# A change to a kernel

A Trainium2 kernel in raw Bass. Each change is traced through the code before it is run; then its result is given, and at the end why.

## The inputs

From the reference program:

~~~python
D_MODEL = 1024
BATCH = 1
SEQ = 1024
DEPTH = 1
CTX_LEN = 256
GRID_W = 64
D_MIX = D_MODEL
D_GMLP = D_MIX // 2
G_A = 4
GA_DIM = D_GMLP // G_A
CHUNK_A = 2 * GRID_W
D_MLSTM = D_MIX - D_GMLP
H_B = 4
HV = D_MLSTM // H_B
HK = HV // 2
D_QK = H_B * HK
CONV_W = 3
CHUNK_B = 128
N_GATES = 4 * H_B
D_IN = 2 * D_GMLP + 2 * D_QK + 2 * D_MLSTM + N_GATES
D_FF = 4 * D_MODEL
ALPHA = (2 * DEPTH) ** 0.25
BETA = (8 * DEPTH) ** -0.25
LN_EPS = 1e-5
_first_inputs = first_inputs
_narrow_inputs = first_inputs
DEPTH_2 = 2
HEAD_DIM = 64
ROT_DIM = HEAD_DIM // 4
ROPE_THETA = 500000.0
BLOCK = 128
NORM_EPS = 1e-6
RWKV_HEADS = 6
RWKV_WIDTH = RWKV_HEADS * HEAD_DIM
DECAY_RANK = 64
ICL_RANK = 64
GN_EPS = 64e-5
DECAY_SCALE = math.exp(-0.5)
DSA_HEADS = 4
DSA_WIDTH = DSA_HEADS * HEAD_DIM
IDX_HEADS = 8
IDX_DIM = 32
IDX_ROT_DIM = IDX_DIM // 4
DSA_TOPK = 256
DIL_WINDOWS = (128, 512, 2048)
DIL_RATES = (1, 4, 16)
DIL_GROUPS = 3
DIL_HEADS_PER_GROUP = 2
PLE_DIM = 256
def setup_inputs(seed=0):
    out = dict(first_inputs(seed))
    for name, value in second_inputs(seed + 1).items():
        if name != "x":
            out[name + "_2"] = value
    return out
def setup_inputs(seed=0):
    import zlib
    import numpy as np
    out = dict(_drawn_inputs(seed))
    spreads = {}
    factors = {'norm_g_2': 8.0,
     'rwkv_w_up_2': 200.0,
     'rwkv_a0_2': 8.0,
     'rwkv_a_up_2': 4.734,
     'rwkv_k_k_2': 200.0,
     'rwkv_k_a_2': 8.0,
     'rwkv_r_k_2': 5.496,
     'rwkv_ln_g_2': 200.0,
     'rwkv_ln_b_2': 200.0,
     'ple_norm_g_2': 200.0,
     'p_2': 57.995,
     'rwkv_w0_2': 39.774,
     'ple_w_gate_2': 64.0,
     'ple_w_proj_2': 58.278}
    for name, (base, spread) in spreads.items():
        noise = np.random.default_rng([zlib.crc32(name.encode()), seed]).standard_normal(out[name].shape)
        drawn = base * np.exp(spread * noise) if base else spread * noise
        out[name] = __import__('jax').numpy.asarray(drawn.astype(out[name].dtype))
    for name, factor in factors.items():
        out[name] = (out[name] * factor).astype(out[name].dtype)
    return out
~~~

## The kernel

This version passes the check below. Parts that the changes do not touch are left out, as marked.

~~~python
from collections import Counter
from contextlib import ExitStack
import math
import numpy as np
from itertools import chain, islice
import concourse.bass as bass
from concourse import mybir
F32 = mybir.dt.float32
U8 = mybir.dt.uint8
BF16 = mybir.dt.bfloat16
ALU = mybir.AluOpType
ACT = mybir.ActivationFunctionType
X = mybir.AxisListType.X
P = 128
D = 1024
KC = D // P
SEQ = 1024
CTX = 256
NT = SEQ // P
NTC = CTX // P
DMA = 16
COL = 512
# ... lines 23 to 33 left out
START = 0
ROOM = 10368
def carve(room, at, shape):
    n = math.prod(shape)
    v = room[:, at:at + n]
    names = "abcdef"[:len(shape)]
    if len(shape) == 1:
        return v
    return v.rearrange(f"p ({' '.join(names)}) -> p {' '.join(names)}", **dict(zip(names, shape)))
class Phase:
# ... lines 44 to 60 left out
    def sb(self, name, shape, dt=F32):
        return self.stack.enter_context(self.nc.sbuf_tensor(f"{self.name}_{name}", shape, dt))
    def ps(self, name, shape, dt=F32):
        return self.stack.enter_context(self.nc.psum_tensor(f"{self.name}_{name}", shape, dt))
    def sem(self, name):
        s = self.numbers.enter_context(self.nc.semaphore(f"{self.name}_{name}"))
        self.sems.append(s)
        return s
# ... lines 69 to 73 left out
    def __exit__(self, *a):
        if a[0] is None:
            nums = sorted(s.num for s in self.sems)
            first = 0
            for i, n in enumerate(nums):
                if i + 1 == len(nums) or nums[i + 1] != n + 1:
                    self.nc.sync.sem_clear(range(nums[first], n + 1))
                    first = i + 1
# ... lines 82 to 85 left out
        self.eng, self.sem, self.base, self.k, self.n = eng, sem, trip * per_trip, 0, per_trip
# ... lines 87 to 113 left out
def front(nc, A, hT, hC, W):
    NA, NCH, G = NT + NTC, 4, 4
    HK = KC // 2
    with Phase(nc, "front") as ph:
# ... lines 118 to 126 left out
        acc = ph.ps("acc", [P, 2, COL])
# ... lines 128 to 130 left out
        (cond_in, const_in, bias_in, padded, cond_silu, step, ada_made, part_out, cols_made, mod_ready, var_ready, sd_ready, normed, turned, placed) = (
            ph.sem(n) for n in names.split())
# ... lines 133 to 141 left out
        with ph.block() as block:
            @block.sync
            def _(sp):
                def rows(n):
# ... lines 146 to 286 left out
def mlstm_in(nc, A, S, hT, hC, WO):
# ... lines 288 to 292 left out
    CHUNKS = ZIN_CHUNKS
# ... lines 294 to 304 left out
    with Phase(nc, "zin") as ph:
# ... lines 306 to 319 left out
        acc = ph.ps("acc", [P, 2, COL])
# ... lines 321 to 336 left out
        N_CONST = 10
# ... lines 338 to 340 left out
        with ph.block() as block:
# ... lines 342 to 405 left out
            def _(pe):
# ... lines 407 to 441 left out
                def first(j):
# ... lines 443 to 458 left out
                def second(j):
# ... lines 460 to 717 left out
    at = ROW_LAT + MID_ORDER[n] * P
    sp.dma_start(M["uv"][n % 3], S["z1"][at:at + P, 0:1024].rearrange("p (a n) -> p a n", a=2)).then_inc(M["z_in"][n % 3], DMA)
def mid_load_o(sp, S, M, n):
    at = ROW_LAT + MID_ORDER[n] * P
# ... lines 722 to 734 left out
        ins = dve.bn_stats(st[:, j, q, :], M["H"][:, MID_ORDER[n], 0, q * P:(q + 1) * P])
    s(ins)
    for q in range(5):
        ins = dve.bn_aggr(mv[:, j, q, :], st[:, j, q, :])
# ... lines 739 to 748 left out
    s(dve.tensor_tensor(v, v, M["rows"][:, 0, :], ALU.mult))
    dve.tensor_tensor(v, v, M["rows"][:, 1, :], ALU.add).then_inc(M["vn_ready"], 1)
# ... lines 751 to 757 left out
    act.activation(v, v, ACT.Identity, scale=sd[:, j, 4:5], bias=nb[:, j, 4:5]).then_inc(M["vn_scaled"], 1)
    for q in range(4):
        h = M["H"][:, MID_ORDER[n], 0, q * P:(q + 1) * P]
        ins = act.activation(h, h, ACT.Identity, scale=sd[:, j, q:q + 1], bias=nb[:, j, q:q + 1])
    ins.then_inc(M["hs_scaled"], 1)
    yield
N_MID_CONST = 10
# ... lines 765 to 767 left out
def mlstm_chain(nc, A, S, M, F, hT, wt):
# ... lines 769 to 774 left out
    with Phase(nc, "chain") as ph:
        own = ph.sb("own", [P, NS_, H_B, VA])
        nums = [carve(M["pair"], 0, [2, NJ, VA]), ph.sb("num", [P, 2, NJ, VA])]
# ... lines 778 to 789 left out
        acc = ph.ps("acc", [P, 2, COL])
# ... lines 791 to 796 left out
        with ph.block() as block:
# ... lines 798 to 923 left out
            def _(act):
                def second(i):
# ... lines 926 to 944 left out
                for i in range(NT):
# ... lines 946 to 948 left out
                    for d in range(2):
                        act.wait_ge(inter_made, START + 2 * i + d + 1)
                        for hd in range(H_B):
                            m = 4 * d + hd
                            ins = act.activation(t[:, i % 2, m, :], inter[:, (2 * i + d) % 3, hd % 2, (hd // 2) * VA:(hd // 2 + 1) * VA], ACT.Copy,
                                                 scale=e[:, i, 1, m:m + 1])
# ... lines 955 to 961 left out
                first = mid_groups(act, M, 0)
# ... lines 963 to 1003 left out
def mid(nc, A, S, ph, W, M, F, hT, Z):
    row = lambda q: S["mod"][0, q * D:(q + 1) * D]
    NG = G_A
    ident, wsT, bs, rows, big, scale, shift, H, const_in = (M[n] for n in "ident wsT bs rows big scale shift H const_in".split())
# ... lines 1008 to 1017 left out
    tr, wo = ph.ps("tr", [P, 2, COL]), ph.ps("wo", [P, 2, 2, COL])
# ... lines 1019 to 1021 left out
        ph.sem(n) for n in "gstep mstep dstep scale_ready o_ready mixed_ready y_ready".split())
    names = "turned taken_a taken_v wo_made summed var1 sd1 nb1 scaled1 x1_ready var2 sd2r nbr2 xn_ready".split()
    turned, taken_a, taken_v, wo_made, summed, var1, sd1, nb1, scaled1, x1_ready, var2, sd2r, nbr2, xn_ready = (ph.sem(n) for n in names)
    N_CONST = N_MID_CONST
    group = lambda q: slice(q * P, (q + 1) * P)
# ... lines 1027 to 1034 left out
    with ph.block() as block:
# ... lines 1036 to 1091 left out
        def _(dve):
# ... lines 1093 to 1101 left out
            def gains(n):
                mid_gains(dve, s, M, n)
# ... lines 1104 to 1114 left out
            def residual(n):
                k = n % 3
                dve.wait_ge(x_in[k], START + (n // 3 + 1) * DMA)
                if n >= 3:
                    dve.wait_ge(stored[k], START + n // 3 * DMA)
                    dve.wait_ge(xn_ready, START + n - 2)
                for c in range(2):
                    at = slice(c * COL, (c + 1) * COL)
                    dve.wait_ge(wo_made, START + 2 * n + c + 1)
                    s(dve.scalar_tensor_tensor(t[k][:, at], x[:, k, at], ALPHA, wo[:, n % 2, c, :], ALU.mult, ALU.add))
                dve.sem_inc(summed, 1)
                if n == DONE:
                    return
                if n >= 1:
                    dve.wait_ge(scaled1, START + n)
                moments(t[k], 0, var1)
# ... lines 1131 to 1136 left out
            def slope(n, q, root, ready):
                dve.wait_ge(root, START + n + 1)
                s(dve.reciprocal(sd2[:, q:q + 1], sd2[:, q:q + 1]))
                dve.scalar_tensor_tensor(nb2[:, q:q + 1], mv2[:, q, 0:1], -1.0, sd2[:, q:q + 1], ALU.mult, ALU.mult).then_inc(ready, 1)
            def second(n):
# ... lines 1142 to 1242 left out
        def _(pe):
# ... lines 1244 to 1250 left out
            def turn(kind, n):
                k = turn_index(kind, n)
                pe.wait_ge(y_ready if kind == 1 else xn_ready, START + n + 1)
                if k >= 1:
                    pe.wait_ge(taken_a, START + k)
                    pe.wait_ge(taken_v, START + k)
                src = y if kind == 1 else xn
                for q in range(KC):
                    mm = pe.transpose(tr[:, q // 4, group(q % 4)], src[:, n % 2, group(q)], ident[:, :])
                mm.then_inc(turned, 1)
            def product(n, c):
                k = turn_index(1, n)
                pe.wait_ge(taken_a, START + k + 1)
# ... lines 1264 to 1269 left out
            pe.wait_ge(const_in, START + N_CONST * DMA)
# ... lines 1271 to 1273 left out
            for p in range(NT + 2):
# ... lines 1275 to 1278 left out
                if 0 <= p - 2 < DONE:
                    turn(2, p - 2)
                if p < NT:
                    product(p, 1)
                if p + 1 < NT:
                    turn(1, p + 1)
def mlp(nc, A, S, F, hT, Z):
    FB = D_FF // P
    HF = FB // 2
    HT = NT // 2
    QT = HT * P // 2
    row = lambda q: S["mod"][0, q * D:(q + 1) * D]
    group = lambda q: slice(q * P, (q + 1) * P)
    rounds = []
    for half in range(2):
        rounds += [("up", half, 0, q) for q in range(HF)]
        rounds += [("down", half, pair, q) for pair in range(2) for q in range(HF)]
    NR = len(rounds)
    first_of = lambda kind, half, pair=0: rounds.index((kind, half, pair, 0))
    up_index = lambda v: rounds[v][1] * HF + rounds[v][3]
    pass_index = lambda v: 2 * rounds[v][1] + rounds[v][2]
    B1, B2, B3, B4, B5, B6, B7 = 0, 5, 3, 6, 2, 1, 4
    TURN = 7
    with Phase(nc, "mlp") as ph:
        aT = ph.sb("aT", [P, FB, HT * P])
        w = carve(Z["room"], 0, [2, KC * COL])
        v, x15 = carve(Z["room"], 8 * D, [2, COL]), carve(Z["room"], 9 * D, [2, COL])
        sums = ph.sb("sums", [P, 2, 3, COL])
        asums = ph.sb("asums", [P, 2, 3, P])
        tsums = carve(F["big"], 0, [3, KC // 2, QT])
        b1 = ph.sb("b1", [P, FB])
        rows = ph.sb("rows", [P, 4, D])
        scale = ph.sb("scale", [P, KC])
        x, t, xn = ph.sb("x", [P, 2, D]), [F["big"][:, 3 * D:4 * D], F["last"][:, 0:D]], ph.sb("xn", [P, D])
        st, mv, sd, nb = ph.sb("st", [P, 2, 2, 6]), ph.sb("mv", [P, 2, 2]), ph.sb("sd", [P, 2]), ph.sb("nb", [P, 2])
        ss = ph.sb("ss", [P, NT])
        ident = ph.sb("ident", [P, P])
        bk = ph.ps("bk", [P, 8, COL])
        const_in, b1_in, w_in, x_in, stored = ph.sem("const_in"), ph.sem("b1_in"), Z["mlp_w"], *([ph.sem(f"{n}{j}") for j in range(2)] for n in ("x_in", "stored"))
        names = "done summed tsummed part copied vready squared pair_made pair_copied pair_summed dstep astep step".split()
        done, summed, tsummed, part, copied, vready, squared, pair_made, pair_copied, pair_summed, dstep, astep, step = (ph.sem(n) for n in names)
        names = "b_ready xg_ready gated t_ready var1 sd1 nb1 centered x2_ready sq var2 sd2 rs2 xn_ready turned taken_a taken_v".split()
# ... lines 1321 to 1326 stand in the diff
        LO, HI = slice(0, KC // 2), slice(KC // 2, KC)
        tok = lambda half, j: slice((2 * half + j) * QT, (2 * half + j + 1) * QT)
        def w_up(n):
            a = w[:, n // 2 % 2, :].rearrange("p (k s n) -> p k s n", k=KC, s=2)
            c = group(n % 2)
# ... lines 1332 to 1335 left out
        def a_down(n):
            pair, q = rounds[n][2:]
            return aT[:, q, group(2 * pair)], aT[:, HF + q, group(2 * pair)], aT[:, q, group(2 * pair + 1)], aT[:, HF + q, group(2 * pair + 1)]
        w_sum = lambda n, j: sums[:, n % 2, j, :].rearrange("p (k c) -> p k c", k=KC // 2)
# ... lines 1340 to 1348 stand in the diff
                def weights(i):
                    kind, half, pair, q = rounds[2 * i]
                    if i >= 2:
                        sp.wait_ge(done, START + 2 * (i - 1))
                    if kind == "up":
# ... lines 1354 to 1364 left out
                def store(n):
                    sp.wait_ge(x2_ready, START + n + 1)
# ... lines 1367 to 1370 left out
                sp.dma_start(ident[:, :], A["ident"]).then_inc(const_in, DMA)
# ... lines 1372 to 1378 stand in the diff
                        sp.wait_ge(fin_x1, START + 1)
# ... lines 1380 to 1382 left out
                    if i in stores:
                        g = stores.index(i)
# ... lines 1385 to 1394 left out
            def _(gp):
                gp.wait_ge(fin_in, START + 2 * DMA)
                gp.wait_ge(fin_centered, START + 1)
# ... lines 1398 to 1409 stand in the diff
                def s(ins):
# ... lines 1411 to 1417 left out
                def token_sums(half):
                    b11, b12, b21, b22 = hT[:, LO, tok(half, 0)], hT[:, LO, tok(half, 1)], hT[:, HI, tok(half, 0)], hT[:, HI, tok(half, 1)]
                    dve.wait_ge(done, START + first_of("down", 0))
# ... lines 1421 to 1478 left out
                def combine_pass(g):
# ... lines 1480 to 1491 left out
                    dve.tensor_tensor(t[0][:, hi], c1, bk[:, B6, :], ALU.add).then_inc(pair_summed, 1)
                    dve.wait_ge(pair_made, at + 4)
                    dve.tensor_tensor(t[0][:, lo], c1, bk[:, B2, :], ALU.add).then_inc(pair_summed, 1)
                    dve.wait_ge(pair_made, at + 5)
                    dve.wait_ge(pair_summed, at + 1)
                    dve.tensor_tensor(t[1][:, hi], t[0][:, hi], bk[:, B7, :], ALU.add).then_inc(pair_summed, 1)
                    dve.wait_ge(pair_made, at + 6)
                    dve.wait_ge(pair_summed, at + 3)
                    dve.tensor_tensor(t[1][:, lo], t[1][:, hi], bk[:, B4, :], ALU.add).then_inc(pair_summed, 1)
                    dve.wait_ge(pair_copied, START + 2 * g + 2)
                    dve.tensor_tensor(t[0][:, hi], t[0][:, hi], c5, ALU.add).then_inc(pair_summed, 1)
                    dve.wait_ge(pair_made, at + 7)
                    dve.wait_ge(pair_summed, at + 5)
                    dve.tensor_tensor(t[0][:, hi], t[0][:, hi], bk[:, B3, :], ALU.add).then_inc(pair_summed, 1)
                    dve.tensor_tensor(t[1][:, hi], t[1][:, hi], c5, ALU.add).then_inc(pair_summed, 1)
                def weighted(n):
                    j = n % 2
                    dve.wait_ge(x_in[j], START + (n // 2 + 1) * DMA)
                    dve.scalar_tensor_tensor(x[:, j, :], x[:, j, :], ALPHA, rows[:, 1, :], ALU.mult, ALU.add).then_inc(xg_ready, 1)
                def residual(n):
                    j = n % 2
                    dve.wait_ge(pair_summed, START + 7 * (n // 2 + 1))
                    dve.tensor_tensor(t[j][:, :], t[j][:, :], rows[:, 0, :], ALU.mult).then_inc(gated, 1)
                    dve.wait_ge(gated, START + n + 1)
                    dve.wait_ge(xg_ready, START + n + 1)
                    dve.tensor_tensor(t[j][:, :], t[j][:, :], x[:, j, :], ALU.add).then_inc(t_ready, 1)
                    yield
                    dve.wait_ge(t_ready, START + n + 1)
                    if n >= 2:
                        dve.wait_ge(centered, START + n - 1)
                    for c in range(2):
                        ins = dve.bn_stats(st[:, j, c, :], t[j][:, c * COL:(c + 1) * COL])
                    s(ins)
                    s(dve.bn_aggr(mv[:, j, :], st[:, j, :, :]))
                    dve.tensor_scalar(sd[:, j:j + 1], mv[:, j, 1:2], LN_EPS, None, ALU.add).then_inc(var1, 1)
                    yield
                    dve.wait_ge(sd1, START + n + 1)
# ... lines 1529 to 1534 stand in the diff
                def slope(n):
                    dve.wait_ge(sd2, START + n + 1)
                    dve.reciprocal(ss[:, n:n + 1], ss[:, n:n + 1]).then_inc(rs2, 1)
# ... lines 1538 to 1544 stand in the diff
                        dve.wait_ge(fin_x1, START + 1)
                    for c in range(2):
# ... lines 1547 to 1559 left out
                first, second = iter(()), iter(())
                for n in range(NR):
# ... lines 1562 to 1569 left out
                    if n == first_of("down", 0) + 6:
                        token_sums(1)
                        dve.wait_ge(const_in, START + N_CONST * DMA)
# ... lines 1573 to 1576 left out
                    for m in (0, 2, 4):
                        k = n - after[m]
                        if k == 0:
                            first, second = residual(m), residual(m + 1)
                            next(first, None)
                        if k == 1:
                            next(second, None)
                            next(first, None)
                        if k == 2:
                            next(second, None)
# ... lines 1587 to 1608 stand in the diff
            def _(act):
                count = [0]
                def copies(n):
# ... lines 1612 to 1614 left out
                    if u == HF:
                        act.wait_ge(pair_summed, START + 14)
                    act.wait_ge(part, START + 3 * u + 1)
                    act.activation(x15[:, u % 2, :], bk[:, 4 * (u % 2) + 1, :], ACT.Copy).then_inc(copied, 1)
                def squares_up(n):
# ... lines 1620 to 1622 left out
                    if u == HF:
                        act.wait_ge(done, START + first_of("up", 1))
# ... lines 1625 to 1633 left out
                def pass_copies(g):
                    if g % 2 == 0:
                        act.wait_ge(vready, START + HF * (g // 2 + 1))
                    else:
                        act.wait_ge(pair_summed, START + 7 * g)
                    act.wait_ge(pair_made, START + 7 * g + 1)
                    act.activation(x15[:, 0, :], bk[:, B1, :], ACT.Copy).then_inc(pair_copied, 1)
                    act.wait_ge(pair_made, START + 7 * g + 3)
                    act.activation(x15[:, 1, :], bk[:, B5, :], ACT.Copy).then_inc(pair_copied, 1)
# ... lines 1643 to 1657 left out
                def scaled(n):
# ... lines 1659 to 1662 left out
                    act.activation(xn[:, :], t[j][:, :], ACT.Copy, scale=ss[:, n:n + 1]).then_inc(xn_ready, 1)
                def place(n, h):
# ... lines 1665 to 1667 left out
                    ins.then_inc(taken_a, 1)
# ... lines 1669 to 1671 left out
                def fin_center():
                    act.wait_ge(fin_nb, START + 1)
                    act.activation(t[1], t[1], ACT.Identity, scale=sd[:, 1:2], bias=nb[:, 1:2]).then_inc(fin_centered, 1)
                def fin_norm():
                    act.wait_ge(fin_nb, START + 2)
                    act.activation(xn[:, :], t[1], ACT.Identity, scale=sd[:, 1:2], bias=nb[:, 1:2]).then_inc(fin_xn, 1)
# ... lines 1678 to 1683 left out
                for n in range(NR):
                    if n == first_of("down", 0, 1):
                        act.wait_ge(const_in, START + N_CONST * DMA)
# ... lines 1687 to 1695 left out
                        fin_norm()
                    if n in (7, 8):
# ... lines 1698 to 1704 stand in the diff
                                recenter(m + e)
                            if k == at[2]:
# ... lines 1707 to 1728 left out
            def _(pe):
# ... lines 1730 to 1733 left out
                def up(n):
# ... lines 1735 to 1763 left out
                def down(n):
                    q = rounds[n][3]
                    g = pass_index(n)
                    first, final = q == 0, q == HF - 1
# ... lines 1768 to 1777 left out
                    if again:
                        pe.wait_ge(pair_copied, START + 2 * (g - 1) + 1)
                    m1 = pe.matmul(bk[:, B1, :], a11, b11, start=first, stop=final)
                    pe.wait_ge(summed, START + 2 * n + 1)
                    if again:
                        pe.wait_ge(pair_summed, at + 1)
                    m2 = pe.matmul(bk[:, B6, :], s2, t2, start=first, stop=final)
                    if again:
                        pe.wait_ge(pair_copied, START + 2 * (g - 1) + 2)
                    m3 = pe.matmul(bk[:, B5, :], s1, t1, start=first, stop=final)
                    if again:
                        pe.wait_ge(pair_summed, at + 2)
# ... lines 1790 to 1792 left out
                    if again:
                        pe.wait_ge(pair_summed, at + 3)
                    m5 = pe.matmul(bk[:, B7, :], a21, b12, start=first, stop=final)
                    pe.wait_ge(summed, START + 2 * n + 2)
                    if again:
                        pe.wait_ge(pair_summed, at + 4)
                    m6 = pe.matmul(bk[:, B4, :], a22, t4, start=first, stop=final)
                    if again:
                        pe.wait_ge(pair_summed, at + 6)
                    m7 = pe.matmul(bk[:, B3, :], s4, b22, start=first, stop=final)
                    if final:
# ... lines 1804 to 1809 left out
                        m7.then_inc(pair_made, 1)
                        pe.wait_ge(pair_made, START + 7 * g + 7)
# ... lines 1812 to 1817 stand in the diff
                        pe.wait_ge(taken_a, START + (2 * n + h if n < 6 else n + 6))
                    if n == 7:
                        pe.wait_ge(taken_v, START + 1)
                    if n >= 6:
                        pe.wait_ge(pair_summed, START + 28)
                    for q in range(4):
                        mm = pe.transpose(bk[:, bank, group(q)], xn[:, group(4 * h + q)], ident[:, :])
                    mm.then_inc(turned, 1)
                def fin_turn(h):
                    if h == 0:
                        pe.wait_ge(const_in, START + N_CONST * DMA)
# ... lines 1829 to 1831 left out
                    for q in range(4):
                        mm = pe.transpose(bk[:, TURN, group(q)], xn[:, group(4 * h + q)], ident[:, :])
                    mm.then_inc(fin_turned, 1)
                for n in range(NR):
                    if n in (7, 8):
                        fin_turn(n - 7)
                    (up if rounds[n][0] == "up" else down)(n)
                    for m in range(6):
# ... lines 1840 to 1848 stand in the diff
             "scond": carve(Z["room"], 9 * D, [KC, 32]), "sel": fp.sb("sel", [P, 2])}
        W["w_in"] = [fp.sem(f"zin_w{j}") for j in range(2)]
        F = {"big": fp.sb("big", [P, KC * COL]), "scale": fp.sb("scale", [P, KC]), "shift": fp.sb("shift", [P, KC])}
        wt1 = carve(F["big"], 0, [KC, COL])
        with nc.sbuf_tensor("hC", [P, KC, CTX], F32) as hC, nc.sbuf_tensor("zin_wt0", [P, KC, COL], F32) as wt0:
# ... lines 1854 to 1887 left out
RW = 384
# ... lines 1889 to 1901 left out
def rwkv_constants(A, l, early):
    row = lambda n: rows_to_all(A[f"rwkv_{n}_2"][l])
    V, at = {}, 0
# ... lines 1905 to 1907 left out
    rows, ups = V["rows"], V["ups"]
    first = [(ups[0:64, :], A["rwkv_w_up_2"][l]), (ups[64:128, :], A["rwkv_a_up_2"][l]), (rows[:, 0, :], row("w0")), (rows[:, 1, :], row("a0")),
# ... lines 1910 to 1917 left out
    V, at = {}, 0
# ... lines 1919 to 1923 left out
class Opening:
    NAMES = "wd_turned wdT_ready lowrank pre halved sig cums cums_out ex_ready fn_ready f_ready x4_ready r6_ready step".split()
    def __init__(self, ph, L, hT, V, low, high):
        self.sem = {n: ph.sem(n) for n in self.NAMES}
# ... lines 1928 to 1971 left out
    def vector(self, dve):
        s, V = self.sem, self.V
        la, k2, bb, t1, f, fn, x4, yo = (self.spare[n] for n in ("la", "k2", "bb", "t1", "f", "fn", "x4", "yo"))
        rows, kk0 = V["rows"], self.kk[:, 0, :]
# ... lines 1976 to 2018 left out
def rwkv(nc, A, S, l, hT, Z, L, W, ph):
    NG = 3
    LV = 5
    with ph:
        O = L["opening"]
        V = rwkv_constants(A, l, L["early"])["views"]
        ident = L["ident"]
        id64, tri, blk, masks, first, levels, rows, ups = (V[n] for n in "id64 tri blk masks first levels rows ups".split())
# ... lines 2027 to 2035 left out
        r2, tr = ph.sb("r2", [P, RW]), ph.sb("tr", [P, RW])
        St = ph.sb("St", [P, RW])
        bk = ph.ps("bk", [P, 8, 512])
        first_in, const_in, in_ = L["rw_first"], L["rw_const"], L["rw_in"]
# ... lines 2040 to 2047 left out
        N_FIRST, N_CONST = 6, 6
# ... lines 2049 to 2543 left out
def dsa_attend(nc, A, S, l_, hT, Z, L_, B, sc, rph):
    NM = NT * DSA_H
    R = rwkv_constants(A, l_, L_["early"])
    with Phase(nc, "datt") as ph:
        room = Z["room"]
# ... lines 2549 to 2560 left out
        acc = ph.ps("acc", [P, 2, 2, COL])
        tp = ph.ps("tp", [P, 2, 4, P])
        po = ph.ps("po", [P, 2, 512])
        ones_set, step, gstep, made, masked, expd, turned, pT_ready, o_made, oT_taken, rows_made, inv_ready, o_read, row_done, chosen, mask_ready, kept_made, kept_taken, kk_ready = (
# ... lines 2565 to 2577 left out
        with ph.block() as block:
# ... lines 2579 to 2598 left out
            def _(pe):
# ... lines 2600 to 2625 left out
                def turn(u, h):
                    p, b0, nb = units[u]
                    m, k = 2 * p + h, 2 * u + h
                    pe.wait_ge(expd, START + m + 1)
                    if k >= 2:
                        pe.wait_ge(pT_ready, START + k - 1)
                    for b in range(nb):
                        mm = pe.transpose(tp[:, k % 2, b, :], att[:, m % 4, (b0 + b) * P:(b0 + b + 1) * P], ident[:, :])
                    mm.then_inc(turned, 1)
# ... lines 2635 to 2813 left out
def dil_buffers(Z):
    room = Z["room"]
# ... lines 2816 to 2840 left out
def dilated(nc, A, S, l, Z, L, W):
    NG = 3
    with Phase(nc, "dil") as ph:
# ... lines 2844 to 2855 left out
        made, masked, expd, turned_p, pT_ready, o_made, o_out = (
            ph.sem(n) for n in "made masked expd turned_p pT_ready o_made o_out".split())
        const_in, in_ = L["dil_const"], L["dil_in"]
# ... lines 2859 to 2863 left out
        with ph.block() as block:
# ... lines 2865 to 2932 left out
            def _(pe):
# ... lines 2934 to 2942 left out
                def scores(m):
# ... lines 2944 to 2947 left out
                    first = n - 1 if has_prev(m) else n
# ... lines 2949 to 2988 left out
def tail(nc, A, S, l, ph, W, hT, Z, L, out):
# ... lines 2990 to 2998 left out
    yr, gd = carve(L["spare"], 6252, [2, D]), ph.sb("gd", [P, 2, RW])
    room = Z["room"]
    yT, xT = (carve(room, q * 2 * D, [2, KC, P]) for q in range(2))
    x = carve(room, 4 * D, [4, D])
    sg, xa = room[:, 8 * D:9 * D], room[:, 9 * D:10 * D]
    xb = carve(L["spare"], 8300, [D])
    junk = ph.sb("junk", [P, D], BF16)
    ss = ph.sb("ss", [P, 2, NT])
    tr, wo, wg, wp = (ph.ps(n, [P, 2, COL]) for n in ("tr", "wo", "wg", "wp"))
    ln_in, g_in, ml_in = (ph.sem(n) for n in ("ln_in", "g_in", "ml_in"))
    y_in, x_in = [ph.sem("y_in0"), ph.sem("y_in1")], [ph.sem(f"x_in{k}") for k in range(4)]
    stored = [ph.sem(f"stored{k}") for k in range(4)]
    names = "mstep exped mix_ready scaled_y merged turned taken_a taken_v proj_made projected wo_made x1_half x1_ready sq1 var1 sd1 rs1 xa_ready".split()
    mstep, exped, mix_ready, scaled_y, merged, turned, taken_a, taken_v, proj_made, projected, wo_made, x1_half, x1_ready, sq1, var1, sd1, rs1, xa_ready = (
        ph.sem(n) for n in names)
    names = "wg_made sigmoid gated x2_ready sq2 var2 sd2 rs2 xb_ready".split()
    wg_made, sigmoid, gated, x2_ready, sq2, var2, sd2, rs2, xb_ready = (ph.sem(n) for n in names)
# ... lines 3016 to 3027 left out
    with ph.block() as block:
        @block.sync
        def _(sp):
            def rows(n):
# ... lines 3032 to 3040 left out
            def residual(n):
                at = slice(n * P, (n + 1) * P)
                if n >= 4:
                    sp.wait_ge(stored[n % 4], START + n // 4 * DMA)
                    sp.wait_ge(xb_ready, START + n - 3)
                sp.dma_start(x[:, n % 4, :], S["x"][at, :]).then_inc(x_in[n % 4], DMA)
# ... lines 3047 to 3081 left out
        def _(gp):
# ... lines 3083 to 3088 left out
            for n in range(NT):
                j = n % 2
                V = vg[:, j, 0, :]
# ... lines 3092 to 3284 left out
        def _(pe):
            def turn(kind, n, ready, src):
                k = turn_index(kind, n)
                pe.wait_ge(ready, START + n + 1)
                if kind == 1:
                    pe.wait_ge(blended, START + n + 1)
                if k >= 1:
                    pe.wait_ge(taken_a, START + k)
                    pe.wait_ge(taken_v, START + k)
                for q in range(KC):
                    mm = pe.transpose(tr[:, q // 4, (q % 4) * P:(q % 4 + 1) * P], src[:, q * P:(q + 1) * P], ident[:, :])
                mm.then_inc(turned, 1)
# ... lines 3297 to 3326 left out
            for p in range(-1, NT + 3):
# ... lines 3328 to 3341 left out
                if 0 <= p + 1 < NT:
                    turn(1, p + 1, merged, yr[:, (p + 1) % 2, :])
                if p + 5 < NT:
                    proj_product(p + 5)
                if one and now:
                    gate_product(p - 1, 1)
# ... lines 3348 to 3353 stand in the diff
    sp.dma_start(wt[:, i % 2, :, 0:w], A["w_in_2"][l].rearrange("(k p) n -> p k n", p=P)[:, :, c:c + w]).then_inc(sem, DMA)
def win2(nc, A, S, l, hT, Z, L, B, sc):
    CHUNKS = WIN_CHUNKS
    NCH, LOCAL, RING = len(CHUNKS), 3, 3
# ... lines 3358 to 3360 left out
    shapes = [i for i in order if CHUNKS[i][0] in ("g", "low")]
    G, LOW, R, K = (next(i for i, c in enumerate(CHUNKS) if c[0] == n) for n in ("g", "low", "r", "k"))
# ... lines 3363 to 3368 stand in the diff
        tmp, cs = carve(room, 8064, [4, NT * 40]), carve(room, 9344, [NT, 2, 12])
        n6, k_k = carve(room, 9536, [NT, RWH]), room[:, 9584:9584 + RW]
        ikd, kd = carve(early, 0, [NT, 4, IDX_D]), carve(early, 1024, [NT, 2, HD])
        ot, kk, ident, causal = B["ot"], B["kk"], L["ident"], B["causal"]
        zp = ph.sb("zp", [P, NT, RW])
        rl = ph.sb("rl", [P, 4, 2, COL])
        acc = ph.ps("acc", [P, RING, COL])
        tp = ph.ps("tp", [P, 4, P])
        pair = ph.ps("pair", [P, 4, COL])
        warm = ph.sb("warm", [P, 1])
        last_stored = L["last_stored"]
        (const_in, mu_in, made, evicted, roped, turned, placed, scored, relu, summed, ranged, rstep, zp_in, gstep, dstep, g_shifted, d_shifted, shaped, keyed, squared, n6_ready,
         root) = (ph.sem(n) for n in ("const_in mu_in made evicted roped turned placed scored relu summed ranged rstep zp_in gstep dstep "
                                                           "g_shifted d_shifted shaped keyed squared n6_ready root").split())
        w_in, stored = [Z["win_w"][l], ph.sem("w_in1")], [ph.sem(f"stored{j}") for j in range(2)]
        search = dsa_search(ph, B, sc)
        z2 = S["z2"][1:SEQ + 1, :]
        def shift(eng, i, step, q0, done):
# ... lines 3387 to 3391 left out
            eng.wait_ge(step, START + 2 * (q - q0) + 1)
            eng.tensor_tensor(d, d, bc_mid(mu[:, q, 0:w], NT), ALU.mult).then_inc(step, 1)
            eng.wait_ge(step, START + 2 * (q - q0) + 2)
            eng.tensor_tensor(z, z, d, ALU.add).then_inc(done, 1)
        with ph.block() as block:
            @block.sync
            def _(sp):
                def load(i):
                    if i >= 2:
                        sp.wait_ge(made, START + (i - 1) * NT)
# ... lines 3402 to 3440 left out
            @block.tensor
# ... lines 3442 to 3449 stand in the diff
                    for k in range(q0, q0 + KC // 2):
                        mm = pe.matmul(acc[:, u % RING, 0:w], hT[:, k, t * P:(t + 1) * P], wt[:, i % 2, k, 0:w], start=k == 0, stop=k == KC - 1)
                    if q0 > 0:
                        mm.then_inc(made, 1)
                def turn(n, a, b, dup):
                    t, j = n % NT, n // NT
                    if n == 0:
                        pe.wait_ge(const_in, START + 3 * DMA)
                    pe.wait_ge(roped, START + j + 1)
                    if n >= 1:
                        pe.wait_ge(placed, START + n)
                    pe.transpose(tp[:, 0, :], ot[:, j, t, a:a + P], ident[:, :])
                    pe.transpose(tp[:, 1, :], ot[:, j, t, b:b + P], ident[:, :])
                    pe.transpose(tp[:, 2, :], dup[:, t, :, :], ident[:, :]).then_inc(turned, 1)
# ... lines 3464 to 3475 left out
                for i in range(NCH):
                    for t in range(NT if i + 1 < NCH else KEPT[0]):
# ... lines 3478 to 3484 left out
                        if i == 3:
                            turn(NT + t, 0, P, kd)
# ... lines 3487 to 3490 left out
            def _(act):
# ... lines 3492 to 3498 stand in the diff
                    if kind == "idx":
                        act.activation(ot[:, 0, t, 0:288], z[:, 0:288], ACT.Copy)
                        act.activation(B["iw"][:, t, :], z[:, 288:296], ACT.Copy, scale=float(IDX_H) ** -0.5).then_inc(evicted, 1)
# ... lines 3502 to 3508 left out
                def place(n, qT, kT):
# ... lines 3510 to 3512 left out
                    act.activation(kT[:, at], tp[:, 2, :], ACT.Copy).then_inc(placed, 1)
                def rectify(g):
# ... lines 3515 to 3517 left out
                    for p in range(2):
# ... lines 3519 to 3521 left out
                        act.activation(rl[:, e % 4, :, 0:w], pair[:, 2 * p:2 * p + 2, 0:w], ACT.Relu, scale=float(IDX_D) ** -0.5).then_inc(relu, 1)
# ... lines 3523 to 3620 left out
def layer(nc, A, S, l, hT, Z, out):
    with Phase(nc, "layer") as lp:
# ... lines 3623 to 3629 left out
        with ExitStack() as st:
            sb = lambda n, sh: st.enter_context(nc.sbuf_tensor(f"{n}_{l}", sh, F32))
            B = {"qT": sb("d_qT", [P, 2, SEQ]), "kT": sb("d_kT", [P, SEQ]), "iqT": sb("d_iqT", [P, 2, SEQ]), "ikT": sb("d_ikT", [P, SEQ]),
                 "v": sb("d_v", [P, NT, HD]), "iw": sb("d_iw", [P, NT, IDX_H]), "g": sb("d_g", [P, NT, 256]),
                 "lo": sb("d_lo", [P, NS]), "hi": sb("d_hi", [P, NS]), "causal": sb("d_causal", [P, P]),
                 "ot": carve(spare, 0, [2, NT, RW]), "kk": carve(spare, 6144, [NT, RW])}
            sc = [sb(f"d_sc{t}", [P, (t + 1) * P]) for t in range(T0, NT)]
            win2(nc, A, S, l, hT, Z, L, B, sc)
            rph = Phase(nc, "rwkv")
            dsa_attend(nc, A, S, l, hT, Z, L, B, sc, rph)
        with Phase(nc, "tail") as ph:
            W = {"proj": ph.sb("w_proj", [P, 2, D]), "pT": ph.sb("pT", [P, 2, SEQ]), "loaded": [ph.sem(f"w_loaded{k}") for k in range(3)]}
            rwkv(nc, A, S, l, hT, Z, L, W, rph)
            W["out"], W["gate"] = ph.sb("w_out", [P, KC, D]), ph.sb("w_gate", [P, KC, D])
            dilated(nc, A, S, l, Z, L, W)
            tail(nc, A, S, l, ph, W, hT, Z, L, out)
def second_block(nc, A, S, hT, Z, out):
    for l in range(LAYERS):
        layer(nc, A, S, l, hT, Z, out if l == LAYERS - 1 else None)
def constants_2():
# ... lines 3650 to 3656 left out
    pair = (s // 2 == t // 2)
# ... lines 3658 to 3686 left out
def build_program(nc, A, out):
# ... lines 3688 to 3691 left out
    with Phase(nc, "across") as ph:
        hT = ph.sb("hT", [P, KC, SEQ])
        Z = {"room": ph.sb("room", [P, ROOM]), "mlp_w": [ph.sem(f"mlp_w{j}") for j in range(2)], "win_w": [ph.sem(f"win_w{l}") for l in range(LAYERS)]}
# ... lines 3695 to 3713 left out
~~~

## The check

Each version is built for the chip and then run in the instruction-level simulator with its race detector on. The run must end, and the outputs must be finite and agree with the reference within bounds. A version can fail by a data race, a semaphore race, a deadlock, NaN or inf, wrong values, a read of memory that it has not written, or a refusal by the build. The simulator fills memory that was never written with NaN and refuses most reads of bytes that still belong to an earlier tile.

## Change 1, to the kernel above

~~~diff
--- before.py
+++ after.py
@@ -1321,6 +1321,8 @@
         b_ready, xg_ready, gated, t_ready, var1, sd1, nb1, centered, x2_ready, sq, var2, sd2, rs2, xn_ready, turned, taken_a, taken_v = (ph.sem(n) for n in names)
         fin_in, fin_var, fin_sd, fin_nb, fin_centered, fin_step, fin_x1, fin_stored, fin_xn, fin_turned, fin_taken = (
             ph.sem(n) for n in "fin_in fin_var fin_sd fin_nb fin_centered fin_step fin_x1 fin_stored fin_xn fin_turned fin_taken".split())
+        win_made = ph.sem("win_made")
+        win_wt, win_cols = carve(Z["room"], 0, [KC, RW]), WIN_CHUNKS[0][2]
         LAST = slice((NT - 1) * P, NT * P)
         w2 = A["w2"][0].rearrange("(f p) n -> p f n", p=P)
         N_CONST = 6
@@ -1340,9 +1342,8 @@
         TURN_AT = {}
         for n in range(6):
             g = n // 2
-            start = first_of("up", 1) if g == 1 else first_of("down", g // 2, 1) if g == 0 else first_of("down", 1, 1)
-            gap = 1 if g == 1 else 2
-            TURN_AT[n] = [start + (3 if g == 1 else 5) + gap * (2 * (n % 2) + h) for h in range(2)]
+            start = first_of("up", 1) if g == 1 else first_of("down", g // 2, 1)
+            TURN_AT[n] = [start + 7 + 3 * (n % 2) + h for h in range(2)]
         with ph.block() as block:
             @block.sync
             def _(sp):
@@ -1372,7 +1373,7 @@
                 for q, src in enumerate((row(5), A["b2"][0], A["ln2_g"][0], A["ln2_b"][0])):
                     sp.dma_start(rows[:, q, :], rows_to_all(src)).then_inc(const_in, DMA)
                 sp.dma_start(scale[:, :], columns(A["norm_g_2"][0]), allow_slow_non_contiguous=True).then_inc(const_in, DMA)
-                stores = [first_of("down", 0, 1) // 2 + 5, first_of("up", 1) // 2 + 4, first_of("down", 1, 1) // 2 + 5]
+                stores = [first_of("down", 0, 1) // 2 + 5, first_of("up", 1) // 2 + 5, first_of("down", 1, 1) // 2 + 5]
                 for i in range(2, NR // 2):
                     weights(i)
                     if i == 6:
@@ -1398,12 +1399,6 @@
                 gp.tensor_tensor(t[1], t[1], x[:, 0, :], ALU.mult).then_inc(fin_step, 1)
                 gp.wait_ge(fin_step, START + 1)
                 gp.tensor_tensor(t[1], t[1], x[:, 1, :], ALU.add).then_inc(fin_x1, 1)
-                gp.wait_ge(const_in, START + N_CONST * DMA)
-                for n in range(NT):
-                    gp.wait_ge(centered, START + n + 1)
-                    gp.tensor_tensor(t[n % 2][:, :], t[n % 2][:, :], rows[:, 2, :], ALU.mult).then_inc(b_ready, 1)
-                    gp.wait_ge(b_ready, START + n + 1)
-                    gp.tensor_tensor(t[n % 2][:, :], t[n % 2][:, :], rows[:, 3, :], ALU.add).then_inc(x2_ready, 1)
             @block.vector
             def _(dve):
                 count = [0, 0]
@@ -1529,6 +1524,14 @@
                     s(dve.reciprocal(sd[:, j:j + 1], sd[:, j:j + 1]))
                     dve.scalar_tensor_tensor(nb[:, j:j + 1], mv[:, j, 0:1], -1.0, sd[:, j:j + 1], ALU.mult, ALU.mult).then_inc(nb1, 1)
                     yield
+                def gains(n):
+                    j = n % 2
+                    dve.wait_ge(centered, START + n + 1)
+                    dve.tensor_tensor(t[j][:, :], t[j][:, :], rows[:, 2, :], ALU.mult).then_inc(b_ready, 1)
+                    yield
+                    dve.wait_ge(b_ready, START + n + 1)
+                    dve.tensor_tensor(t[j][:, :], t[j][:, :], rows[:, 3, :], ALU.add).then_inc(x2_ready, 1)
+                    yield
                 def mean(n):
                     dve.wait_ge(sq, START + n + 1)
                     dve.tensor_scalar(ss[:, n:n + 1], ss[:, n:n + 1], 1.0 / D, NORM_EPS, ALU.mult, ALU.add).then_inc(var2, 1)
@@ -1538,7 +1541,7 @@
                 def place(n):
                     dve.wait_ge(turned, START + 2 * n + 2)
                     for q in range(4, 8):
-                        ins = dve.tensor_scalar(hT[:, q, n * P:(n + 1) * P], bk[:, B5, group(q - 4)], scale[:, q:q + 1], None, ALU.mult)
+                        ins = dve.tensor_scalar(hT[:, q, n * P:(n + 1) * P], bk[:, B3, group(q - 4)], scale[:, q:q + 1], None, ALU.mult)
                     ins.then_inc(taken_v, 1)
                 def moments(k):
                     if k:
@@ -1587,22 +1590,34 @@
                             next(first, None)
                         if k == 3:
                             next(second, None)
-                        for e, at in ((0, (2, 3) if m == 2 else (4, 5)), (1, (4, 5) if m == 2 else (6, 7))):
-                            if k == at[0]:
+                        if k == 3:
+                            first_gains, second_gains = gains(m), gains(m + 1)
+                        if k in (3, 4):
+                            next(first_gains)
+                        if k in (5, 6):
+                            next(second_gains)
+                        for e in range(2):
+                            if k == 5 + 2 * e:
                                 mean(m + e)
-                            if k == at[1]:
+                            if k == 6 + 2 * e:
                                 slope(m + e)
                     if rounds[n][0] == "down" and rounds[n][3] == HF - 1:
                         combine_pass(pass_index(n))
-                first, second = residual(6), residual(7)
-                for _ in range(2):
-                    next(first)
-                    next(second)
+                first, second, first_gains, second_gains = residual(6), residual(7), gains(6), gains(7)
+                next(first)
                 next(first)
                 next(second)
-                for n in (6, 7):
-                    mean(n)
-                    slope(n)
+                next(first)
+                next(second)
+                next(first_gains)
+                next(second)
+                next(first_gains)
+                next(second_gains)
+                mean(6)
+                slope(6)
+                next(second_gains)
+                mean(7)
+                slope(7)
                 place(6)
                 place(7)
             @block.scalar
@@ -1698,7 +1713,7 @@
                         fin_place(n - 7)
                     for m in (0, 2, 4):
                         k = n - (first_of("up", 1) if m == 2 else first_of("down", m // 4, 1))
-                        for e, at in ((0, (1, 2, 2, 3) if m == 2 else (1, 2, 4, 5)), (1, (2, 3, 4, 5) if m == 2 else (2, 3, 6, 7))):
+                        for e, at in ((0, (1, 2, 5, 6)), (1, (2, 3, 7, 9))):
                             if k == at[0]:
                                 center(m + e)
                             if k == at[1]:
@@ -1812,6 +1827,18 @@
                         pe.sem_inc(done, 1)
                     else:
                         m7.then_inc(done, 1)
+                def win_tile(u):
+                    if u == 0:
+                        pe.wait_ge(taken_a, START + 2 * WIN_AHEAD[0])
+                        pe.wait_ge(Z["win_w"][0], START + DMA)
+                    if u in (0, 2):
+                        pe.wait_ge(pair_copied, START + 7 + u // 2)
+                    else:
+                        pe.wait_ge(pair_summed, START + {1: 22, 3: 24, 4: 23}[u])
+                    for k in range(KC):
+                        mm = pe.matmul(bk[:, u if u < 3 else u + 1, 0:win_cols], hT[:, k, u * P:(u + 1) * P], win_wt[:, k, 0:win_cols], start=k == 0, stop=k == KC - 1)
+                    if u == WIN_AHEAD[0] - 1:
+                        mm.then_inc(win_made, 1)
                 def turn(n, h, bank):
                     pe.wait_ge(xn_ready, START + n + 1)
                     if 2 * n + h >= 1:
@@ -1840,9 +1867,14 @@
                         for h in range(2):
                             if TURN_AT[m][h] == n:
                                 turn(m, h, TURN)
-                for n in (6, 7):
-                    turn(n, 0, TURN)
-                    turn(n, 1, B5)
+                for u in range(4):
+                    win_tile(u)
+                turn(6, 0, TURN)
+                turn(6, 1, B3)
+                win_tile(4)
+                turn(7, 0, TURN)
+                turn(7, 1, B3)
+                pe.wait_ge(win_made, START + 1)
 def first_block(nc, A, S, hT, Z):
     with Phase(nc, "first") as fp:
         W = {"out": carve(Z["room"], 0, [2, KC, COL]), "gate": Z["room"][:, 8 * D:9 * D], "loaded": fp.sem("w_loaded"), "ready": fp.sem("w_ready"),
@@ -3348,6 +3380,7 @@
 WIN_CHUNKS = [("idx", DSA0 + 384, 296), ("qkv", DSA0, 384), ("dg", DSA0 + 680, 256), ("", DIL0, 384), ("v", 2 * RW, RW), ("", DIL0 + 384, 384),
               ("g", 3 * RW, RW), ("gate", DIL0 + 1152, 384), ("low", 4 * RW, P), ("r", 0, RW), ("k", RW, RW), ("", DIL0 + 768, 384)]
 KEPT = list(range(NT - 3, NT))
+WIN_AHEAD = (5, 0)
 def win_weights(sp, A, Z, l, i, sem):
     kind, c, w = WIN_CHUNKS[i]
     wt = carve(Z["room"], 0, [2, KC, RW])
@@ -3363,6 +3396,7 @@
     slot = lambda i: i if i < 2 else (i - LOCAL) % 2
     groups = [(t, c, hq) for t in range(T0, NT) for c in range(0, (t + 1) * P, COL) for hq in range(2)]
     EARLY = 5
+    AHEAD = WIN_AHEAD[l]
     with Phase(nc, "win2") as ph:
         room, early = Z["room"], L["early"]
         wt, mu = carve(room, 0, [2, KC, RW]), carve(room, 6144, [len(order), RW])
@@ -3442,8 +3476,12 @@
             def _(pe):
                 def half(i, t, q0):
                     w, u = CHUNKS[i][2], i * NT + t
+                    if u < AHEAD:
+                        if q0 > 0:
+                            pe.sem_inc(made, 1)
+                        return
                     if q0 == 0:
-                        if t == 0:
+                        if t == 0 or u == AHEAD:
                             pe.wait_ge(w_in[i % 2], START + (i // 2 + 1) * DMA)
                         if u >= RING:
                             pe.wait_ge(evicted, START + u + 1 - RING)
@@ -3492,7 +3530,7 @@
                 def evict(i, t):
                     kind, c, w = CHUNKS[i]
                     u, j = i * NT + t, slot(i)
-                    z = acc[:, u % RING, :]
+                    z = acc[:, u % RING, :] if u < RING or u >= AHEAD else pair[:, u - RING, :]
                     act.wait_ge(made, START + u + 1)
                     if i >= LOCAL + 2 and t == 0:
                         act.wait_ge(stored[j], START + (i - LOCAL) // 2 * DMA)
~~~

### Trace

1. Hunks in order.
   - mlp gains semaphore `win_made`, and view `win_wt` of room columns 0..3071, width 296.
   - `TURN_AT` becomes start+7+3*(n%2)+h.
   - The middle store index moves from +4 to +5.
   - The GpSimd loop over rows 2 and 3 goes. DVE gains a generator `gains` (t, `b_ready`, `x2_ready`).
   - DVE `place` reads bank B3 instead of B5.
   - The DVE loop and tail are rescheduled, and so is the ACT tuple.
   - PE gains `win_tile` (banks 0, 1, 2, 4, 5); its tail order changes and it waits on `win_made`.
   - `WIN_AHEAD = (5, 0)`. win2 skips matmuls for u<5, increments `made` alone, and evicts u=3,4 from `pair`.

2. Rounds: HF=16, so up0 is 0..15, down0 is 16..31 and 32..47, up1 is 48..63, down1 is 64..79 and 80..95. The starts for m=0,2,4 are 32, 48, 80. The DVE's `after` is left out; the ACT line gives the same three starts.

3. Generator counts. `residual` yields three times. In the tail `first` is advanced three times, `second` three times, and each gains generator twice. In the loop k=3,4 advance `first_gains` and k=5,6 advance `second_gains`; both are created at k=3. No StopIteration.

4. Do the moved adds lose a wait? GpSimd waited on `const_in`, `centered` and `b_ready`. DVE waits `const_in` at round 22, before any gain, and keeps `centered` n+1 and `b_ready` n+1. The second operation reads t after the wait that the Vector same-engine warning in the Trainium skill demands. `bn_stats` reads t before nb1 and centering, so it cannot meet the gain. SBUF fp32 `tensor_tensor` is legal on DVE.

5. Can the in-order DVE stall against ACT in the loop? For m=2 the third advance of `first` (nb1) is at k=2, and ACT's second slot is at k=2 too. DVE waits `centered` at k=3. `x2_ready` for m comes at k=4; ACT's third slot and DVE `mean` are both k=5. For m+1, `x2_ready` is at k=6 and third slot and `mean` are at k=7. `slope` runs at k=6 and 8, while the fourth ACT slot is 6 and 9. If the square root were in the fourth slot, DVE at k=8 would wait on ACT round 9. The bodies in those slots are left out; `scaled`, which waits on the single xn, suits 9, since turn(m,1) is at k=8. The printed lines show no cycle.

6. Turns: n=0 at rounds 39, 40 and n=1 at 42, 43; n=2,3 at 55, 56, 58, 59; n=4,5 at 87, 88, 90, 91. All use bank 7, which no B constant names. xn for m+1 is written at k=9, after the turn at 8, and turned at k=10. For n=2,3 hT columns 256..511 are written during up1, whose tokens are 512 and above. Closed.

7. Stores: i=21, 29, 45 give `done` of at least 40, 56, 88, that is k=8, and `x2_ready` for m+1 is issued at k=6. SP does not starve PE.

8. DVE tail: stats 6, first part of 7, nb1 6, stats 7, gain 6, nb1 7, add 6, multiply 7, mean 6, slope 6, add 7. Suspicion: ACT might square tile 7 before taking the root of tile 6; square 7 needs `x2_ready` 8, which DVE gives only after slope 6, which needs the root. The order of ACT's tail is left out, so nothing printed proves that cycle. It remains a risk.

9. `win_tile` waits against `combine_pass(3)`, base 21. Bank 0 is B1, read by the copy counted 7. Bank 1 is B6, first sum, 22. Bank 2 is B5, copy 8. Bank 4 is B7, third sum, 24. Bank 5 is B2, second sum, 23. Every wait matches its reader. A start flag on each tile's first matmul clears only its own bank. 296 fp32 columns fit a bank.

10. Operands of `win_tile`: hT tiles 0..4 need ten ACT placements; `taken_a` at 10 gives n=0..4, as `turn` uses 2n+h. The weights: `win_weights` lays `wt` out as [2, KC, RW] at offset 0, so slot 0 equals `win_wt`. The load's place in mlp is left out. The semaphore `win_w[0]` is created in `across`, outside win2, and a 16 on it means the load has landed. The overwritten w slot 0 serves rounds up to 93, which the loader must respect as before.

11. Turns 6 and 7: turn(6,1) writes bank 3 after `pair_summed` 28, which covers the B3 reader (sixth of seven). turn(7) waits `taken_v` 1 and `taken_a` 13. DVE reads bank 3 with `turned` 14 and 16. Banks 3 and 7 do not touch banks 0, 1, 2, 4, 5, so no kept tile is overwritten. The final `win_made` wait ends the matmuls inside the block, and matmuls complete in order by the Trainium skill's TensorE page.

12. Do the bytes reach win2? mlp's `bk` takes all eight banks. win2 allocates `acc` banks 0..2, `tp` bank 3, `pair` banks 4..7. Tiles 0..2 are acc[u]; tiles 3,4 are pair[0], pair[1], banks 4 and 5, the same as u+1. The names differ but the addresses agree; the writes are real, so nothing is unwritten there. The phase boundary lies between writer and reader, and no printed line touches PSUM between them.

13. `made`: PE issues five bare increments, each at its q0>0 call, before any matmul increment. ACT's wait on u+1 for u<5 has its data already. For u=5, bank 5%3=2 waits `evicted` 3, which frees tile 2; u=6 waits 4 (bank 0), u=7 waits 5, u=8 waits 6 (bank 2 after tile 5). u=5 also takes the weight wait through `u == AHEAD`. The SP wait of `made` 8 for load 2 still follows matmuls 5..7. For l=1, AHEAD=0 and `u < RING or u >= 0` gives the old path.

14. Could scores write `pair` banks 4,5 before tiles 3,4 leave? Turns of the idx keys wait `roped`, which depends on the evicted idx slot; the exact lines are left out, but scoring needs data from that eviction. ACT order also puts evictions 3,4 first.

15. Weighing: the riskiest new access is ACT's read of `pair[:, 0:2]` holding mlp's results; it is closed by the bank order of the allocations and by `pe.wait_ge(win_made, START + 1)`. The remaining doubt is a slot or tail order in ACT (steps 5 and 8) giving a hang. The counts printed all agree, so the forecast is a pass.

Verdict before the run: it passes the check (chance of passing: 77 in 100).

### Result

The version read memory that it had not written, or went out of bounds.

~~~text
RuntimeError: Attempt to read data for psum tensor win2_acc (id: 14) accessed memory that's potentially conflicting with
  - mlp_bk (line 64, 
~~~

## Trying a fix

The message, cut after "(line 64,", refuses a read through `win2_acc` (id 14) because its bytes still belong to `mlp_bk`; 64 goes with `mlp_bk`. `win_tile` writes tiles 0..4 through mlp's `bk`. In win2, `half` now returns before its matmuls for `u < AHEAD`, so `evict` reads tile 0 through a newly allocated `acc` that nothing wrote. Equal addresses do not pass ownership on. The change's `if u < AHEAD` skip sets it off. Tiles 3 and 4, read through `pair`, have the same slip. A repair needs one PSUM tensor alive from mlp's writes through win2's reads, with win2's banks as views of it. Opening it any earlier would collide with earlier phases' PSUM; copying out would add SBUF room. It must be released before `dsa_attend` allocates.

~~~diff
--- before.py
+++ after.py
@@ -1314,5 +1314,5 @@
         ss = ph.sb("ss", [P, NT])
         ident = ph.sb("ident", [P, P])
-        bk = ph.ps("bk", [P, 8, COL])
+        bk = Z["bk"] = Z["banks"].enter_context(nc.psum_tensor("mlp_bk", [P, 8, COL], F32))
         const_in, b1_in, w_in, x_in, stored = ph.sem("const_in"), ph.sem("b1_in"), Z["mlp_w"], *([ph.sem(f"{n}{j}") for j in range(2)] for n in ("x_in", "stored"))
         names = "done summed tsummed part copied vready squared pair_made pair_copied pair_summed dstep astep step".split()
@@ -3407,7 +3407,7 @@
         zp = ph.sb("zp", [P, NT, RW])
         rl = ph.sb("rl", [P, 4, 2, COL])
-        acc = ph.ps("acc", [P, RING, COL])
-        tp = ph.ps("tp", [P, 4, P])
-        pair = ph.ps("pair", [P, 4, COL])
+        banks = ph.ps("bk", [P, 8, COL]) if l else Z["bk"]
+        acc, pair = banks[:, 0:RING, :], banks[:, 4:8, :]
+        tp = banks[:, RING, :].rearrange("p (b n) -> p b n", b=4)
         warm = ph.sb("warm", [P, 1])
         last_stored = L["last_stored"]
@@ -3674,4 +3674,5 @@
             sc = [sb(f"d_sc{t}", [P, (t + 1) * P]) for t in range(T0, NT)]
             win2(nc, A, S, l, hT, Z, L, B, sc)
+            Z["banks"].close()
             rph = Phase(nc, "rwkv")
             dsa_attend(nc, A, S, l, hT, Z, L, B, sc, rph)
@@ -3731,4 +3732,5 @@
         hT = ph.sb("hT", [P, KC, SEQ])
         Z = {"room": ph.sb("room", [P, ROOM]), "mlp_w": [ph.sem(f"mlp_w{j}") for j in range(2)], "win_w": [ph.sem(f"win_w{l}") for l in range(LAYERS)]}
+        Z["banks"] = ExitStack()
         first_block(nc, A, S, hT, Z)
         second_block(nc, A, S, hT, Z, out)
~~~

All five tiles are written and read through one tensor, with `acc` in banks 0..2, `tp` in 3 and `pair` in 4..7, so ownership never changes. Space stays eight banks, and `close` frees them before `datt`; on the second layer it finds an empty stack. New risks are a release order that crosses the SBUF contexts, left-out code that allocates PSUM between mlp and win2, and a race or hang in ACT's left-out schedule that the refusal hid. A pass is likelier than not. Chance of passing: 77 in 100.

The patched version passed the check.

The run confirms that one live tensor satisfies the ownership check and that no further fault shows; no chip ran it. The intended banks and the work stay the same, so the patch mends ownership and lifetime and likely only quiets the check. The whole change is kept. "Opening it any earlier would collide" is too broad: `mid`'s `tr` and `wo` need six banks, but opening just before `mlp` was not excluded. Whether anything between `mlp` and `win2` allocates PSUM rested on left-out lines; all eight banks stay held there, and the pass shows that nothing needed one.

## Why change 1 failed

The deciding rule is the check's: most reads of bytes that still belong to an earlier tile are refused, even where the new tensor lies at the same addresses. Before the change `half` issued matmuls for every tile of win2, so win2's own `acc` was written before `evict` read it.

A chip has no tile owners; the skill's PSUM page says data persist within a process. If the allocator gives banks 0 to 2, 3 and 4 to 7, as intended, and no omitted code writes there, only the checker objects (not run).

The trace in hindsight. Step 12 went wrong: "The names differ but the addresses agree; the writes are real, so nothing is unwritten there." It met the exact place and then closed it on physical address. It did not apply the check's separate ownership rule. The printed code was enough: `ph.ps` enters each `psum_tensor` in its phase's stack, and mlp and win2 each make their own.

Step 15 repeated the error by naming bank order and `pe.wait_ge(win_made, START + 1)` as the closing lines. That wait proves the matmuls finished; it says nothing about which tensor owns the bytes. The possible hangs of steps 5 and 8 were left open; the patch does not alter the ACT schedule, and the patched version passed. The counts of steps 9 and 13 recount correctly.

To carry over. When a change leaves results in PSUM for a later phase, check that the reader uses the same live tensor that was written, not merely a new tensor at the same banks. A completion wait and equal addresses do not satisfy a checker that tracks which tensor owns the bytes.
